# A change to a kernel

A Trainium2 kernel in raw Bass. Each change is traced through the code before it is run; then its result is given, and at the end why.

## The inputs

From the reference program:

~~~python
D_MODEL = 1024
BATCH = 1
SEQ = 512
DEPTH = 2
GRID_W = 64
CTX_LEN = 256
EPS = 1e-6
ADA_SCALE = 0.5
HEAD_DIM = 128
BLOCK = 128
A_Q_HEADS = 8
A_KV_HEADS = 2
A_REP = A_Q_HEADS // A_KV_HEADS
WINDOW = 128
B_Q_HEADS = 8
B_KV_HEADS = 2
B_REP = B_Q_HEADS // B_KV_HEADS
ROPE_THETA = 10000.0
A_Q = A_Q_HEADS * HEAD_DIM
A_KV = A_KV_HEADS * HEAD_DIM
B_Q = B_Q_HEADS * HEAD_DIM
B_KV = B_KV_HEADS * HEAD_DIM
ATTN_SPLITS = [A_Q, A_KV, A_KV, A_Q, B_Q, B_KV, B_KV, B_Q]
ATTN_IN = sum(ATTN_SPLITS)
ATTN_WIDTH = A_Q + B_Q
D_INNER = 2 * D_MODEL
SSM_HEAD_DIM = 64
SSM_HEADS = D_INNER // SSM_HEAD_DIM
SSM_GROUPS = 8
D_STATE = 128
D_CONV = 3
SSM_CHUNK = 128
CONV_DIM = D_INNER + 2 * SSM_GROUPS * D_STATE
SSM_SPLITS = [D_INNER, CONV_DIM, 2 * SSM_HEADS]
SSM_IN = sum(SSM_SPLITS)
kernel_name = "hybrid_ctx_prefix_attn_ssd_backbone"
_drawn_inputs = setup_inputs
def setup_inputs(seed: int = 0) -> dict:
    key = jax.random.key(seed)
    ks = jax.random.split(key, 24)
    na = (DEPTH + 1) // 2
    ns = DEPTH // 2
    nrm = lambda k, shape, scale: jax.random.normal(k, shape, jnp.float32) * scale
    dt0 = jnp.exp(jax.random.uniform(ks[16], (ns, 2, SSM_HEADS), jnp.float32, math.log(1e-3), math.log(1e-1)))
    return {
        "x": nrm(ks[0], (BATCH, SEQ, D_MODEL), 1.0),
        "c": nrm(ks[1], (BATCH, D_MODEL), 1.0),
        "ctx": nrm(ks[2], (BATCH, CTX_LEN, D_MODEL), 1.0),
        "c_ctx": nrm(ks[3], (D_MODEL,), 1.0),
        "w_ada": nrm(ks[4], (DEPTH, D_MODEL, 3 * D_MODEL), ADA_SCALE * D_MODEL ** -0.5),
        "b_ada": nrm(ks[5], (DEPTH, 3 * D_MODEL), 0.01),
        "norm_pre": 1.0 + nrm(ks[6], (DEPTH, D_MODEL), 0.05),
        "norm_post": 1.0 + nrm(ks[7], (DEPTH, D_MODEL), 0.05),
        "attn_w_in": nrm(ks[8], (na, D_MODEL, ATTN_IN), D_MODEL ** -0.5),
        "attn_w_out": nrm(ks[9], (na, ATTN_WIDTH, D_MODEL), ATTN_WIDTH ** -0.5),
        "attn_sink": nrm(ks[10], (na, A_Q_HEADS), 0.5),
        "attn_q_norm": 1.0 + nrm(ks[11], (na, HEAD_DIM), 0.05),
        "attn_k_norm": 1.0 + nrm(ks[12], (na, HEAD_DIM), 0.05),
        "ssm_w_in": nrm(ks[13], (ns, D_MODEL, SSM_IN), D_MODEL ** -0.5),
        "ssm_conv_w": nrm(ks[14], (ns, D_CONV, CONV_DIM), D_CONV ** -0.5),
        "ssm_conv_b": nrm(ks[15], (ns, CONV_DIM), 0.01),
        "ssm_dt_bias": dt0 + jnp.log(-jnp.expm1(-dt0)),
        "ssm_a_log": jnp.log(jax.random.uniform(ks[17], (ns, 2, SSM_HEADS), jnp.float32, 1.0, 16.0)),
        "ssm_d": 1.0 + nrm(ks[18], (ns, SSM_HEADS), 0.1),
        "ssm_norm": 1.0 + nrm(ks[19], (ns, D_INNER), 0.05),
        "ssm_w_out": nrm(ks[20], (ns, D_INNER, D_MODEL), D_INNER ** -0.5),
    }
def setup_inputs(seed=0):
    import zlib
    import numpy as np
    out = dict(_drawn_inputs(seed))
    spreads = {}
    factors = {'b_ada': 2.812,
     'norm_post': 2.793,
     'attn_sink': 8.0,
     'attn_q_norm': 8.0,
     'attn_k_norm': 8.0,
     'ssm_conv_b': 8.0,
     'ssm_d': 4.044,
     'ssm_norm': 4.054}
    for name, (base, spread) in spreads.items():
        noise = np.random.default_rng([zlib.crc32(name.encode()), seed]).standard_normal(out[name].shape)
        drawn = base * np.exp(spread * noise) if base else spread * noise
        out[name] = __import__('jax').numpy.asarray(drawn.astype(out[name].dtype))
    for name, factor in factors.items():
        out[name] = (out[name] * factor).astype(out[name].dtype)
    return out
~~~

## The kernel

This version passes the check below. Parts that the changes do not touch are left out, as marked.

~~~python
import concourse.bass as bass
from concourse import mybir
from contextlib import ExitStack
P = 128
D_MODEL, SEQ, CTX = 1024, 512, 256
TOK = CTX + SEQ
TT = TOK // P
CT = CTX // P
KT = D_MODEL // P
EPS = 1e-6
HEADS = 16
GROUPS = 4
# ... lines 13 to 17 left out
SSM_GROUPS = 8
SSM_HEADS = 32
GH = SSM_HEADS // SSM_GROUPS
HD = 64
GW = GH * HD
LT = SEQ // P
DIRS = 2
# ... lines 25 to 32 left out
R_LOG, R_EA, R_WE, R_DEC, R_D = 0, 4, 8, 13, 18
TAB_ROWS = 19
STEPS = 5
FWD, BWD = (0, 1, 2, 3, 4), (1, 0, 5, 4, 3)
ROWS = {"sink": (0, 8), "a_log": (8, 72), "dt_bias": (72, 136), "d": (136, 168)}
NROWS = 168
def build(nc, io):
    f32, f32r = mybir.dt.float32, mybir.dt.float32r
    ALU, ACT, AX = mybir.AluOpType, mybir.ActivationFunctionType, mybir.AxisListType
    PE_, V_, A_, G_ = nc.tensor, nc.vector, nc.scalar, nc.gpsimd
# ... lines 43 to 50 left out
    def f(ap):
        return ap.bitcast(f32)
# ... lines 53 to 140 left out
    for name, n in (("U", 3 * TOK + SEQ), ("sz", LT * GW), ("E", DIRS * GH * P), ("y1", 2 * GW), ("y2", GW),
                    ("y3", GW), ("yg", GW)):
# ... lines 143 to 146 left out
    with ExitStack() as s:
        rows1 = sbuf(s, "rows1", [P, NROWS - 8])
        TAB = sbuf(s, "TAB", [P, TAB_ROWS, 2 * SSM_HEADS])
        GP = sbuf(s, "GP", [P, TAB_ROWS, DIRS, GH])
# ... lines 151 to 155 left out
        gsel = sbuf(s, "gsel", [P, DIRS, GH], f32r)
# ... lines 157 to 163 left out
        xt = sbuf(s, "xt", [P, TT, GW])
        xthi = sbuf(s, "xthi", [P, LT, GW], f32r)
        xtlo = sbuf(s, "xtlo", [P, LT, GW], f32r)
# ... lines 167 to 170 left out
        xw = sbuf(s, "xw", [P, 2, DIRS * GW])
        xwhi = sbuf(s, "xwhi", [P, 2, DIRS * GW], f32r)
        xwlo = sbuf(s, "xwlo", [P, 2, DIRS * GW], f32r)
        hcur = sbuf(s, "hcur", [P, DIRS * GW])
        hdec = sbuf(s, "hdec", [P, DIRS * GW])
        Hhi = sbuf(s, "Hhi", [P, LT, DIRS, GW], f32r)
        Hlo = sbuf(s, "Hlo", [P, LT, DIRS, GW], f32r)
        Wm = sbuf(s, "Wm", [P, GH * P])
        Mf = sbuf(s, "Mf", [P, GH * P])
        Mhi = sbuf(s, "Mhi", [P, GH * P], f32r)
        Mlo = sbuf(s, "Mlo", [P, GH * P], f32r)
        xD = sbuf(s, "xD", [P, 2, GW])
        thz = sbuf(s, "thz", [P, LT * GW])
        CTH = sbuf(s, "CTH", [P, TOK])
        yss = sbuf(s, "yss", [P, 2])
        ynm = sbuf(s, "ynm", [P, GW])
# ... lines 187 to 204 left out
    s_weight_hi, s_weight_lo, s_weight_used = sem("weight_hi"), sem("weight_lo"), sem("weight_used")
# ... lines 206 to 251 left out
    W_DT = W_OUT0 + 2 * KT
    W_SSM = W_DT + 1
    W_OUT1 = W_SSM + 6 * SSM_GROUPS
    USES_SSM = [n + 2 * KT // NR for n in USES_OUT0]
    TRI_STEPS = 11
    Q_OUT1 = W_OUT1 - W_SSM
# ... lines 258 to 287 left out
    s_group_columns, s_group_rows = sem("group_columns"), sem("group_rows")
    s_sum_rows = sem("sum_rows")
    s_tokens_transposed, s_tokens_out, s_tokens_hi, s_tokens_lo = sem("tokens_transposed"), sem("tokens_out"), sem("tokens_hi"), sem("tokens_lo")
    s_bc_hi, s_bc_lo = sem("bc_hi"), sem("bc_lo")
    s_z_tanh, s_z_silu = sem("z_tanh"), sem("z_silu")
    s_x_weighted, s_x_weighted_hi, s_x_weighted_lo = sem("x_weighted"), sem("x_weighted_hi"), sem("x_weighted_lo")
    s_state_added, s_state_decayed, s_state_new, s_state_hi, s_state_lo = (sem("state_added"), sem("state_decayed"), sem("state_new"), sem("state_hi"),
                                    sem("state_lo"))
    s_log_decays, s_decays, s_decays_summed, s_cb_decayed, s_cb_decayed_hi, s_cb_decayed_lo = (sem("log_decays"), sem("decays"), sem("decays_summed"),
                                             sem("cb_decayed"), sem("cb_decayed_hi"), sem("cb_decayed_lo"))
    s_y_chunk, s_y_off_scaled, s_y_diag_d, s_y_off_sum, s_y_sum = sem("y_chunk"), sem("y_off_scaled"), sem("y_diag_d"), sem("y_off_sum"), sem("y_sum")
    s_x_d, s_y_gated1, s_y_squares, s_y_variance, s_y_rstd, s_y_normed = (sem("x_d"), sem("y_gated1"), sem("y_squares"), sem("y_variance"),
# ... lines 300 to 313 left out
    def bcast2(ap, n):
        return ap.unsqueeze(2).broadcast_to([P, n, 2])
    block = keep.enter_context(nc.Block())
    @block.sync
    def _(sp):
# ... lines 319 to 346 left out
        for g in range(GROUPS + 1):
# ... lines 348 to 353 left out
            for c in range(2):
                u = 2 * g + 2 + c
                if u < 2 * GROUPS + 2:
                    sp.wait_ge(s_weight_lo, u - 1)
# ... lines 358 to 360 left out
        def head_loads(j):
            for c in range(2):
                sp.wait_ge(s_weight_lo, W_HEAD0 + 2 * (j - 1) + c + 1)
# ... lines 364 to 382 left out
        for c in range(2):
            sp.wait_ge(s_weight_lo, W_OUT0 - 2 + c + 1)
# ... lines 385 to 392 left out
        for c in range(NR, 2 * KT):
# ... lines 394 to 397 left out
            sp.wait_ge(s_weight_lo, W_OUT0 + c - NR + 1)
            sp.dma_start(wraw[:, c % NR], io["w_out0"][c]).then_inc(s_raw_weights_loaded[c % NR], 16)
        sp.wait_ge(s_weight_lo, W_OUT0 + 2 * KT)
        sp.dma_start(wraw[:, NR - 1, :, 0:2 * SSM_HEADS], io["w_dt"]).then_inc(s_raw_weights_loaded[NR - 1], 16)
        def tile_load(q, q3):
            sp.wait_ge(s_weight_lo, W_SSM + q - 2 if not (isinstance(q, int) and q < 3) else W_OUT0 + 2 * KT - 3 + q)
# ... lines 404 to 407 left out
        for t in range(LT):
            sp.dma_start(io["x1_spill"][t], X1[:, CT + t, :]).then_inc(s_x1_stored, 16)
# ... lines 410 to 426 left out
        def out1_load(c):
            if c < NR - 1:
                sp.wait_ge(s_weight_lo, W_OUT1 - 2 + c)
            elif c == NR - 1:
                sp.wait_ge(s_weight_lo, W_DT + 1)
            else:
                sp.wait_ge(s_weight_lo, W_OUT1 + c - NR + 1)
# ... lines 434 to 446 left out
    def window(b, banded):
        if b < CT:
            lo = hi = 0
        elif banded:
            lo, hi = max(0, b - CT - 1), min(LT, b - CT + 2)
# ... lines 452 to 478 left out
    def _(act):
# ... lines 480 to 720 left out
        A_.activation(TAB[:, R_EA:R_EA + LT, :], cF[:, CT:TT, :], ACT.Exp)
        for i in range(STEPS):
            A_.activation(TAB[:, R_DEC + i, 0:SSM_HEADS], cT[:, FWD[i], 0:SSM_HEADS], ACT.Exp)
            last = A_.activation(TAB[:, R_DEC + i, SSM_HEADS:H2_], cT[:, BWD[i], SSM_HEADS:H2_], ACT.Exp)
# ... lines 725 to 751 left out
        def squares(g, c):
            act.wait_ge(s_y_gated1, LT * g + c + 1)
            A_.activation(y1[:, 0:GW], yg, ACT.Square, accum_out=yss[:, 0:1]).then_inc(s_y_squares, 1)
# ... lines 755 to 766 left out
        def decays(g, c):
# ... lines 768 to 770 left out
            for d in range(DIRS):
                for h in range(GH):
                    x = slice((d * GH + h) * P, (d * GH + h + 1) * P)
                    last = A_.activation(E[:, x], psT[:, x], ACT.Exp, bias=GP[:, R_LOG + c, d, h:h + 1])
            last.then_inc(s_decays, 1)
        def weighted_hi(g, i):
            act.wait_ge(s_x_weighted, STEPS * g + i + 1)
            A_.activation(xwhi[:, i % 2], xw[:, i % 2], ACT.Copy).then_inc(s_x_weighted_hi, 1)
# ... lines 779 to 783 left out
        def ssd(g, last):
            G = g + 1
            ps = psT[:, 0:TOK].rearrange("p (t d) -> p t d", t=TT)
            for i in range(3):
                act.wait_ge(s_tokens_transposed, 3 * g + i + 1)
                A_.activation(xt[:, :, i * P:(i + 1) * P] if i < 2 else bthi[:], ps, ACT.Copy).then_inc(s_tokens_out, 1)
            act.wait_ge(s_tokens_out, 3 * g + 2)
            A_.activation(xthi[:], xt[:, CT:TT, :], ACT.Copy).then_inc(s_tokens_hi, 1)
# ... lines 792 to 801 left out
            act.wait_ge(s_group_columns, g + 1)
            decays(g, 0)
            for i in range(STEPS):
                if i + 2 < STEPS:
                    act.wait_ge(s_state_added, STEPS * g + i + 1)
                    weighted_hi(g, i + 2)
                if i:
                    act.wait_ge(s_state_new, STEPS * g + i + 1)
                    A_.activation(Hhi[:, i - 1, 0, :], hcur[:, 0:GW], ACT.Copy)
                    A_.activation(Hhi[:, LT - i, 1, :], hcur[:, GW:2 * GW], ACT.Copy).then_inc(s_state_hi, 1)
# ... lines 812 to 892 left out
    def _(dve):
# ... lines 894 to 920 left out
        for k in range(KT):
# ... lines 922 to 924 left out
            V_.tensor_tensor(hlo[:, k, :], HS0[:, k % 2, :], f(hhi[:, k, :]), ALU.subtract).then_inc(s_h_lo, 1)
# ... lines 926 to 954 left out
        for g in range(GROUPS):
# ... lines 956 to 966 left out
            V_.tensor_tensor(Vlo[:, :, vals], psT[:, 0:TOK].rearrange("p (t d) -> p t d", t=TT),
                             f(Vhi[:, :, vals]), ALU.subtract).then_inc(s_v_lo, 1)
# ... lines 969 to 973 left out
            V_.tensor_tensor(Klo[:, g, :], QR[:], f(Khi[:, g, :]), ALU.subtract).then_inc(s_q_lo, 1)
# ... lines 975 to 982 left out
        def attention(r, last):
            for s in range(SLOTS + 3):
# ... lines 985 to 1022 left out
                if 1 <= s <= SLOTS:
# ... lines 1024 to 1027 left out
                    V_.tensor_tensor(PTlo[:, a // P:TT, q], psT[:, a:TOK].rearrange("p (t q) -> p t q", q=P),
                                     f(PThi[:, a // P:TT, q]), ALU.subtract).then_inc(s_probs_t_lo, 1)
# ... lines 1030 to 1060 left out
        for k in range(HEADS):
            dve.wait_ge(s_y_hi, k + 1)
            V_.tensor_tensor(Ylo[:, k, :], Yraw[:, k % 2, :], f(Yhi[:, k, :]), ALU.subtract).then_inc(s_y_lo, 1)
# ... lines 1064 to 1093 left out
        for t in range(TT):
            out_scaled(0, t, Yo, grow[:, int(t < CT), :])
# ... lines 1096 to 1104 left out
        for k in range(KT):
            dve.wait_ge(s_h_scaled, KT + k + 1)
            V_.tensor_copy(h1hi[:, k, :], HS1[:, k % 2, :]).then_inc(s_h_hi, 1)
            dve.wait_ge(s_h_hi, KT + k + 1)
            V_.tensor_tensor(h1lo[:, k, :], HS1[:, k % 2, :], f(h1hi[:, k, :]), ALU.subtract).then_inc(s_h_lo, 1)
        dve.wait_ge(s_h_lo, KT + KT)
        V_.tensor_scalar(convh[:], cols[:, COLS["conv_w"][0]:COLS["conv_b"][1]], 0.5, None, ALU.mult).then_inc(s_halved_columns, 1)
        V_.tensor_scalar(normh[:], col("ssm_norm", 0, 16), 0.5, None, ALU.mult).then_inc(s_halved_columns, 1)
        def group_taps(g):
            at = convh[:].rearrange("p (j b g) -> p j b g", j=4, b=4)
            V_.tensor_copy(gtap[:, :, 0:2], convh[:].rearrange("p (j b) -> p j b", j=4)[:, :, ds(2 * g, 2)])
            V_.tensor_copy(gtap[:, :, 2:4], at[:, :, 2:4, ds(g, 1)].rearrange("p j b g -> p j (b g)")).then_inc(s_halved_columns, 1)
        dve.wait_ge(s_halved_columns, 2)
        group_taps(0)
        H2_ = 2 * SSM_HEADS
        def outer_taps(g, i, u, ps, n, mid, step, done, k):
            dve.wait_ge(mid, k + 1)
            V_.scalar_tensor_tensor(u[:, 1:n], ps[:, 0:n - 1], tap(0, i), u[:, 1:n], ALU.mult, ALU.add).then_inc(step, 1)
            dve.wait_ge(step, k + 1)
            V_.scalar_tensor_tensor(u[:, 0:n - 1], ps[:, 1:n], tap(2, i), u[:, 0:n - 1], ALU.mult,
                                    ALU.add).then_inc(done, 1)
        def taps_ctx(g, i):
            outer_taps(g, i, U[i], psC, CTX, s_conv_mid_ctx, s_conv_ctx_step, s_conv_ctx, 3 * g + i)
        def taps_lat(g, i):
            outer_taps(g, i, lat(U[i], i), psL[i % 2], SEQ, s_conv_mid_lat, s_conv_lat_step, s_conv_lat, 4 * g + i)
        def silu(g, i):
            dve.wait_ge(s_conv_tanh, 4 * g + i + 1)
            V_.scalar_tensor_tensor(U[i], CTH[:, 0:SEQ if i == 3 else TOK], 1.0, U[i], ALU.add, ALU.mult).then_inc(s_conv_done, 1)
        def rows_b(ap):
            return ap.unsqueeze(1).broadcast_to([P, TT, H2_])
        dve.wait_ge(s_rows_loaded, 16)
        dve.wait_ge(s_x1_stored, 16 * LT)
        dve.wait_ge(s_dt_projected, 2)
        V_.tensor_tensor(dt_x, psT[:, 0:TT * H2_].rearrange("p (t h) -> p t h", t=TT), rows_b(rows1[:, H2_:2 * H2_]),
                         ALU.add).then_inc(s_dt_step, 1)
        dve.wait_ge(s_dt_step, 1)
        V_.scalar_tensor_tensor(dt_nx, dt_x, -1.0, dt_x, ALU.mult, ALU.min).then_inc(s_dt_step, 1)
        dve.wait_ge(s_dt_step, 3)
        V_.tensor_scalar(dt_u, dt_e, 1.0, None, ALU.add).then_inc(s_dt_step, 1)
        dve.wait_ge(s_dt_step, 5)
        V_.scalar_tensor_tensor(dt_e, dt_u, -1.0, dt_e, ALU.add, ALU.subtract).then_inc(s_dt_correction, 1)
        V_.reciprocal(dt_nx, dt_u).then_inc(s_dt_correction, 1)
        dve.wait_ge(s_dt_correction, 2)
        V_.tensor_tensor(dt_e, dt_e, dt_nx, ALU.mult).then_inc(s_dt_correction, 1)
        dve.wait_ge(s_dt_correction, 3)
        V_.tensor_tensor(dt_l, dt_l, dt_e, ALU.subtract).then_inc(s_dt_correction, 1)
        dve.wait_ge(s_dt_correction, 4)
        V_.scalar_tensor_tensor(dt_x, dt_x, 0.0, dt_l, ALU.max, ALU.add).then_inc(s_dt_correction, 1)
        dve.wait_ge(s_dt_correction, 5)
        dve.wait_ge(s_dt_step, 6)
        V_.tensor_scalar(dt_u, dt_x, 1e-37, None, ALU.max)
        V_.tensor_copy(TAB[:, R_D, 0:SSM_HEADS], rows1[:, 2 * H2_:2 * H2_ + SSM_HEADS])
        V_.memset(TAB[:, R_D, SSM_HEADS:H2_], 0.0)
        V_.scalar_tensor_tensor(dt_a, dt_x, -1.0, rows_b(rows1[:, 0:H2_]), ALU.mult, ALU.mult).then_inc(s_a_split, 1)
        dve.wait_ge(s_a_split, 2)
        V_.tensor_tensor(alo[:], dt_a, f(ahi[:]), ALU.subtract).then_inc(s_a_split, 1)
        taps_ctx(0, 0)
        dve.wait_ge(s_running_sums, 2)
        V_.tensor_tensor(dt_nx, psS[:, 0:TT * H2_].rearrange("p (t h) -> p t h", t=TT), acu[:],
                         ALU.subtract).then_inc(s_running_sums, 1)
        dve.wait_ge(s_dt_step, 7)
        V_.tensor_tensor(TAB[:, R_LOG:R_LOG + LT, :], dt_u[:, CT:TT, :], acu[:, CT:TT, :], ALU.subtract)
        dve.wait_ge(s_running_sums, 4)
        for i in range(STEPS):
            V_.tensor_tensor(TAB[:, R_WE + i, 0:SSM_HEADS], dt_l[:, FWD[i], 0:SSM_HEADS], dt_x[:, FWD[i], 0:SSM_HEADS],
                             ALU.mult)
            last = V_.tensor_tensor(TAB[:, R_WE + i, SSM_HEADS:H2_], dt_l[:, BWD[i], SSM_HEADS:H2_],
                                    dt_x[:, BWD[i], SSM_HEADS:H2_], ALU.mult)
        last.then_inc(s_running_sums, 1)
        for i in range(4):
            if 0 < i < 3:
                taps_ctx(0, i)
            taps_lat(0, i)
            silu(0, i)
            if i == 1:
                dve.wait_ge(s_sum_rows, 2)
                V_.tensor_tensor(cumT[H2_:2 * H2_, :], psT[0:H2_, 0:SEQ], f(cumT[0:H2_, :]), ALU.subtract).then_inc(s_sum_rows, 1)
        def variance1(g, c):
            dve.wait_ge(s_y_squares, LT * g + c + 1)
            V_.tensor_scalar(yvv[:, 0:1], yss[:, 0:1], 0.25 / GW, EPS, ALU.mult, ALU.add).then_inc(s_y_variance, 1)
        def by_head(ap, n):
            return ap.rearrange("p (h x) -> p h x", x=n)
        def per_head(ap, d0, d1, n):
            return ap.rearrange("p d h -> p (d h)")[:, d0 * GH:d1 * GH].unsqueeze(2).broadcast_to([P, (d1 - d0) * GH, n])
        dve.wait_ge(s_running_sums, 5)
        def weighted_lo(g, i):
            dve.wait_ge(s_x_weighted_hi, STEPS * g + i + 1)
            V_.tensor_tensor(xwlo[:, i % 2], xw[:, i % 2], f(xwhi[:, i % 2]), ALU.subtract).then_inc(s_x_weighted_lo, 1)
        def decay_sum(g, c):
            dve.wait_ge(s_decays, LT * g + c + 1)
            V_.tensor_tensor(Wm[:], E[:, 0:GH * P], E[:, GH * P:2 * GH * P], ALU.add).then_inc(s_decays_summed, 1)
        def cb_times(g, c):
            dve.wait_ge(s_decays_summed, LT * g + c + 1)
            dve.wait_ge(s_cb_done, LT * g + c + 1)
            V_.tensor_tensor(by_head(Mf[:], P), by_head(Wm[:], P),
                             ybank[1][:, 0:P].unsqueeze(1).broadcast_to([P, GH, P]), ALU.mult).then_inc(s_cb_decayed, 1)
# ... lines 1201 to 1206 stand in the diff
        def ssd(g, last):
            G = g + 1
            w = W_SSM + 6 + 6 * g
            dve.wait_ge(s_triangles, TRI_STEPS + 1)
            if not last:
# ... lines 1212 to 1223 stand in the diff
            if not last:
                ssm_weight_lo(w, 1, 0)
            dve.wait_ge(s_z_tanh, g + 1)
            V_.scalar_tensor_tensor(sz, thz[:], 1.0, psS[:, :], ALU.add, ALU.mult).then_inc(s_z_silu, 1)
            dve.wait_ge(s_group_columns, g + 1)
            for i in range(STEPS):
                if i:
                    dve.wait_ge(s_state_new, STEPS * g + i)
                    V_.tensor_tensor(by_head(hdec[:], HD), by_head(hcur[:], HD), per_head(GP[:, R_DEC + i], 0, DIRS, HD),
                                     ALU.mult).then_inc(s_state_decayed, 1)
                    dve.wait_ge(s_state_decayed, (STEPS - 1) * g + i)
                dve.wait_ge(s_state_added, STEPS * g + i + 1)
                if i == 0:
# ... lines 1237 to 1246 stand in the diff
                if i == 2:
                    if not last:
                        ssm_weight_lo(w + 1, 0, 1)
                    else:
                        for c in range(2):
                            ssm_weight_lo(W_OUT1 + c, (W_OUT1 + c) % 2, c)
                    cb_lo(g, 0)
                if i == 3 and not last:
                    taps_ctx(G, 0)
            if not last:
# ... lines 1257 to 1264 stand in the diff
                dve.wait_ge(s_x_d, n + 1)
                dve.wait_ge(s_y_chunk, n + 1)
                V_.tensor_tensor(y2, ybank[1][:, P:P + GW], xD[:, c % 2], ALU.add).then_inc(s_y_diag_d, 1)
                dve.wait_ge(s_y_off_done, n + 1)
                V_.tensor_tensor(by_head(y1, HD), by_head(ybank[0], HD), per_head(GP[:, R_EA + c], 0, DIRS, HD),
                                 ALU.mult).then_inc(s_y_off_scaled, 1)
                if c < LT - 1:
                    cb_times(g, c + 1)
                dve.wait_ge(s_y_off_scaled, n + 1)
                V_.tensor_tensor(y3, y1[:, 0:GW], y1[:, GW:2 * GW], ALU.add).then_inc(s_y_off_sum, 1)
                if c < LT - 1:
                    cb_lo(g, c + 1)
                dve.wait_ge(s_y_off_sum, n + 1)
                V_.tensor_tensor(y2, y2, y3, ALU.add).then_inc(s_y_sum, 1)
                dve.wait_ge(s_y_sum, n + 1)
                if c:
                    dve.wait_ge(s_y_normed, n)
# ... lines 1282 to 1287 stand in the diff
                if c == 1 and not last:
                    taps_lat(G, 1)
                    ssm_weight_lo(w + 3, 0, 0)
                if c == 2 and not last:
                    silu(G, 1)
                    taps_ctx(G, 2)
                if c == 3 and not last:
                    ssm_weight_lo(w + 4, 1, 1)
            if not last:
                taps_lat(G, 2)
                silu(G, 2)
                taps_lat(G, 3)
                silu(G, 3)
                ssm_weight_lo(w + 5, 0, 2)
        with dve.Fori(0, SSM_GROUPS - 1) as g:
            ssd(g, False)
        ssd(SSM_GROUPS - 1, True)
        for k in range(HEADS):
            dve.wait_ge(s_y_hi, HEADS + k + 1)
            V_.tensor_tensor(Y1lo[:, k, :], Y1raw[:, k % 2, :], f(Y1hi[:, k, :]), ALU.subtract).then_inc(s_y_lo, 1)
            if k == 7:
                for j in range(KT):
                    V_.tensor_scalar(dg1[:, j, :], ident[:], gcolx[:, 1, j, 0:1], None, ALU.mult).then_inc(s_gate1_diag, 1)
        out_first_half(1, Yo1)
        dve.wait_ge(s_gate1_rows_out, 1)
        dve.wait_ge(s_x1_reloaded, 16 * LT)
        out_variance(1, 0)
        for t in range(LT):
            out_scaled(1, t, Yo1, grow1[:])
            if t < LT - 1:
                out_variance(1, t + 1)
            out_added(1, t, X2, Yo1)
    @block.gpsimd
    def _(pool):
        G_.memset(half[:], -0.5).then_inc(s_y_stored, STORED)
        G_.memset(ones[:], 1.0).then_inc(s_constants_made, 1)
        G_.memset(ident[:], 0.0).then_inc(s_constants_made, 1)
        G_.memset(nothing[:], 0.0).then_inc(s_y1_stored, 16)
        pool.wait_ge(s_constants_made, 2)
        G_.affine_select(out=ident[:], in_=ident[:], compare_op=ALU.not_equal, fill=1.0, base=0,
                         pattern=[[-1, P]], channel_multiplier=1).then_inc(s_constants_made, 1)
        pool.wait_ge(s_constants_made, 3)
        G_.tensor_copy(identr[:], ident[:]).then_inc(s_constants_made, 1)
        def inv_sqrt(dst, src, n, done):
            G_.tensor_tensor(dst, src, half[:, 0:n], ALU.pow).then_inc(done, 1)
        def weight_lo(w, par, slot):
            pool.wait_ge(s_weight_hi, w + 1)
            G_.tensor_tensor(wlo[:, par], wraw[:, slot], f(whi[:, par]), ALU.subtract).then_inc(s_weight_lo, 1)
        def modulation(tile0, tile1):
            for n in range(2 * tile0, 2 * tile1):
                if n % 3 != 2:
                    continue
                j, (place, loaded, count) = n // 3, ada_slot(n // 2)
                pool.wait_ge(loaded, count)
                if j >= 2:
                    pool.wait_ge(s_modulation_product_summed, j - 1)
                G_.tensor_tensor(products[j % 2], place, csilu[:, n % 2, :], ALU.mult).then_inc(s_modulation_product, 1)
        pool.wait_ge(s_y_stored, STORED)
        pool.wait_ge(s_silu_c_step, 2)
        modulation(0, ADA_EARLY // 2 + 2)
        pool.wait_ge(s_variance, 1)
        inv_sqrt(rstd[:, 0, 0:TT], vvar[:, 0, 0:TT], TT, s_rstd)
        modulation(ADA_EARLY // 2 + 2, ADA_EARLY)
        weight_lo(0, 0, 0)
        weight_lo(1, 1, 1)
        pool.wait_ge(s_h_lo, KT)
        for m in range(2):
            sign = 1 - 2 * m
            G_.memset(T2[:, m * P:(m + 1) * P], 0.0).then_inc(s_band_masks, 1)
            pool.wait_ge(s_band_masks, 3 * m + 1)
            G_.affine_select(out=T2[:, m * P:(m + 1) * P], in_=T2[:, m * P:(m + 1) * P], compare_op=ALU.is_ge,
                             fill=MASKED, base=0, pattern=[[sign, P]], channel_multiplier=-sign).then_inc(s_band_masks, 1)
            pool.wait_ge(s_band_masks, 3 * m + 2)
            G_.tensor_copy(maskr[:, m, :], T2[:, m * P:(m + 1) * P]).then_inc(s_band_masks, 1)
        def qk_rstd(u, par):
            pool.wait_ge(s_qk_variance, u + 1)
            inv_sqrt(rq[:, par, :], vq[:], TT, s_qk_rstd)
        def q_lo(e, par):
            pool.wait_ge(s_q_hi, e + 1)
            G_.tensor_tensor(Qlo[:, par, :], QR[:], f(Qhi[:, par, :]), ALU.subtract).then_inc(s_q_lo, 1)
        modulation(ADA_EARLY, ADA_EARLY + LATE_AHEAD)
        for g in range(GROUPS):
            cut = ADA_EARLY + LATE_START[g] + LATE_SHARE[g][0]
            weight_lo(2 * g + 2, 0, 0)
            weight_lo(2 * g + 3, 1, 1)
            modulation(ADA_EARLY + LATE_START[g], cut)
            if g >= 2:
                qk_rstd(g - 2, g % 2)
            modulation(cut, ADA_EARLY + LATE_START[g + 1])
        q_lo(GROUPS, 0)
        for c in range(2):
            weight_lo(W_HEAD0 + 2 + c, c, c)
        def attention(r, last):
            for s in range(SLOTS + 3):
                n = SLOTS * r + s
                skip = lambda hs: hs is None or (last and hs == GROUPS - 1)
                if s < SLOTS and s % BLOCKS in (0, 2):
                    hs, v = s // BLOCKS, s % BLOCKS // 2
                    j = 2 * GROUPS * r + 2 * hs + v
                    if v == 0:
                        pool.wait_ge(s_raw_weights_loaded[2 + hs % 2], 16 * (USES_LAST[hs % 2] + hs // 2 + 1) + 16 * 2 * r)
                    pool.wait_ge(s_modulation_product_summed, POOL_LATE + j)
                    G_.tensor_tensor(product0[:], wraw[:, 2 + hs % 2].rearrange("p a b -> p (a b)"), csilu[:, v, :],
                                     ALU.mult).then_inc(s_modulation_product, 1)
                if not skip(hs := due(s, 4, 5)):
                    q_lo(GROUPS + GROUPS * r + hs + 1, (hs + 1) % 2)
                if not skip(hs := due(s, 5, 6)) and (hs + 1) % GROUPS >= 2:
                    qk_rstd(2 * r + hs + 1, (hs + 1) % 2)
                if not skip(hs := due(s, 4, 5)):
                    weight_lo(W_HEAD0 + 2 * (GROUPS * r + hs + 2), 0, 0)
                if not skip(hs := due(s, 7, 8)):
                    weight_lo(W_HEAD0 + 2 * (GROUPS * r + hs + 2) + 1, 1, 1)
        with pool.Fori(0, HEADS // GROUPS - 1) as r:
            attention(r, False)
        attention(HEADS // GROUPS - 1, True)
        for w in range(W_OUT0 + 2, W_OUT0 + 2 * KT):
            weight_lo(w, w % 2, (w - W_OUT0) % NR)
        def out_rstd(layer):
            for t in range(OUT_TILES[layer]):
                pool.wait_ge(s_variance, OUT_VAR[layer] + t + 2)
                inv_sqrt(rstd[:, 1 + 2 * layer, t:t + 1], vvar[:, 1 + 2 * layer, t:t + 1], 1, s_rstd)
        out_rstd(0)
        for b, (t0, t1) in enumerate(NORM_BATCHES):
            pool.wait_ge(s_variance, TT + 3 + b)
            inv_sqrt(rstd[:, 2, t0:t1], vvar[:, 2, t0:t1], t1 - t0, s_rstd)
        H2_ = 2 * SSM_HEADS
        pool.wait_ge(s_weight_hi, W_DT + 1)
        G_.tensor_tensor(wlo[:, 0, :, 0:H2_], wraw[:, NR - 1, :, 0:H2_], f(whi[:, 0, :, 0:H2_]),
                         ALU.subtract).then_inc(s_weight_lo, 1)
        weight_lo(W_SSM, 1, 0)
        pool.wait_ge(s_h_lo, KT + KT)
        G_.tensor_copy(onesr[:], ones[:]).then_inc(s_triangles, 1)
        tri = xt[:, 0, 0:P]
        n = 1
        for d in range(DIRS):
            sign = 1 - 2 * d
            for base, fill, dst in ((ones[:], 0.0, trir[:, d, :]), (None, MASKED, negr[:, d, :])):
                if base is None:
                    pool.wait_ge(s_triangles, n)
                    G_.memset(tri, 0.0).then_inc(s_triangles, 1)
                    n += 1
                    base = tri
                pool.wait_ge(s_triangles, n)
                G_.affine_select(out=tri, in_=base, compare_op=ALU.is_ge, fill=fill, base=0, pattern=[[sign, P]],
                                 channel_multiplier=-sign).then_inc(s_triangles, 1)
                pool.wait_ge(s_triangles, n + 1)
                G_.tensor_copy(dst, tri).then_inc(s_triangles, 1)
                n += 2
        G_.tensor_tensor(eye2[:], ident[:, 0:H2_], ident[:, H2_:2 * H2_], ALU.add).then_inc(s_triangles, 1)
        for q in range(1, 6):
            weight_lo(W_SSM + q, (W_SSM + q) % 2, q % 3)
        def by_head(ap, n):
            return ap.rearrange("p (h x) -> p h x", x=n)
# ... lines 1441 to 1480 stand in the diff
        for c in range(2, 2 * KT):
            weight_lo(W_OUT1 + c, (W_OUT1 + c) % 2, c % NR)
        out_rstd(1)
    @block.tensor
    def _(pe):
        def mm3(out, a_hi, a_lo, b_hi, b_lo, start, stop):
            PE_.matmul(out, a_hi, b_hi, start=start, stop=False, skip_group_check=True)
            PE_.matmul(out, a_hi, b_lo, start=False, stop=False, skip_group_check=True)
            return PE_.matmul(out, a_lo, b_hi, start=False, stop=stop, skip_group_check=True)
        pe.wait_ge(s_constants_made, 4)
        pe.wait_ge(s_x_normed, TT)
        for k in range(KT):
            ps = (psS, psT)[k % 2]
            if k >= 2:
                pe.wait_ge(s_h_scaled, k - 1)
            for t in range(TT):
                last = PE_.transpose(ps[:, t * P:(t + 1) * P], X0[:, t, k * P:(k + 1) * P], ident[:])
            last.then_inc(s_x_transposed, 1)
        def project(e, kind, part, k0, k1, w, done):
            par = kind
            toks = slice(0, CTX) if part == 0 else slice(CTX, TOK)
            out = psC[:, 0:CTX] if part == 0 else psL[kind][:, :]
            for i in range(k0, k1):
                k, m = divmod(i, 3)
                if m == 0 and kind == 0 and part == 0 and isinstance(e, int) and e == 0:
                    pe.wait_ge(s_h_lo, k + 1)
                a = (whi, whi, wlo)[m][:, par, k, :]
                b = (hhi, hlo, hhi)[m][:, k, toks]
                last = PE_.matmul(out, a, b, start=i == 0, stop=i == 3 * KT - 1, skip_group_check=True)
                if i == 3 * KT - 1:
                    last.then_inc(done, 1)
        def ctx_bank_free(e, kind):
            if kind == 0:
                if isinstance(e, int) and e <= GROUPS:
                    if e:
                        pe.wait_ge(s_tanh_ctx, e)
                else:
                    pe.wait_ge(s_gate_ctx, e - GROUPS)
            else:
                pe.wait_ge(s_q_ctx_evacuated, e + 1)
        def lat_bank_free(e, kind):
            if kind == 0:
                if not (isinstance(e, int) and e == 0):
                    pe.wait_ge(s_q_lat_evacuated, e)
            elif isinstance(e, int) and e <= GROUPS:
                if e:
                    pe.wait_ge(s_tanh_lat, e)
            else:
                pe.wait_ge(s_gate_lat, e - GROUPS)
        def tile_ready(w):
            pe.wait_ge(s_weight_hi, w + 1)
            pe.wait_ge(s_weight_lo, w + 1)
        def project_tile(e, kind, w):
            tile_ready(w)
            ctx_bank_free(e, kind)
            project(e, kind, 0, 0, 3 * KT, w, (s_q_ctx_proj, s_g_ctx_proj)[kind])
            lat_bank_free(e, kind)
            project(e, kind, 1, 0, 3 * KT, w, (s_q_lat_proj, s_g_lat_proj)[kind])
        def square_sums(u, e, pairs=None):
            pe.wait_ge(s_q_lat_evacuated, e + 1)
            if not (isinstance(u, int) and u == 0):
                pe.wait_ge(s_qk_variance, u)
            if pairs is not None:
                pe.wait_ge(s_y_gated, pairs)
            for t in range(TT):
                last = PE_.matmul(psV[:, t:t + 1], SQ[:, t * P:(t + 1) * P], ones[:, 0:1],
                                  start=True, stop=True, skip_group_check=True)
            last.then_inc(s_qk_square_sums, 1)
        def finish_kv(g):
            if g >= 2:
                square_sums(g - 2, g)
            pe.wait_ge(s_tanh_lat, g + 1)
            if g >= 1:
                pe.wait_ge(s_v_lo, g)
            if g >= 3:
                pe.wait_ge(s_k_normed, g - 2)
            for t in range(TT):
                last = PE_.transpose(psT[:, t * P:(t + 1) * P], TH[:, t * P:(t + 1) * P], ident[:])
            last.then_inc(s_v_transposed, 1)
            if g >= 2:
# ... lines 1561 to 1571 left out
        def scores(r, s):
# ... lines 1573 to 1581 left out
            if hi > lo:
                keys = slice(CTX + lo * P, CTX + hi * P)
                i = b - CT
# ... lines 1585 to 1601 left out
        def values(r, pair):
# ... lines 1603 to 1609 left out
            todo = [(c, SEQ // P + c, 0, 2) for c in range(CT)]
            if q:
# ... lines 1612 to 1614 left out
                for kt in range(min(lo0, lo1), max(hi0, hi1)):
                    in0, in1 = lo0 <= kt < hi0, lo1 <= kt < hi1
                    if in0 and in1 and slot(kt, lo0, a0) == slot(kt, lo1, a1):
                        todo.append((CT + kt, slot(kt, lo0, a0), 0, 2))
                    else:
                        if in0:
                            todo.append((CT + kt, slot(kt, lo0, a0), 0, 1))
                        if in1:
                            todo.append((CT + kt, slot(kt, lo1, a1), 1, 2))
# ... lines 1624 to 1762 left out
        for i in range(4):
            for part in range(2):
                if i == 3 and part == 0:
                    continue
                tile_start(0, i, part, W_SSM + i, True)
                if i == 1 and part == 1:
                    pe.wait_ge(s_running_sums, 2)
                project1(0, i, part, 0, 3 * KT, (W_SSM + i) % 2)
                if i == 0 and part == 1:
                    running_sums()
                if i == 1 and part == 1:
                    pe.wait_ge(s_dt_step, 1)
                    for t in range(LT):
                        last = PE_.transpose(psT[0:H2_, t * P:(t + 1) * P], acu[:, CT + t, :], ident[:])
                    last.then_inc(s_sum_rows, 1)
        pe.wait_ge(s_sum_rows, 3)
        def ssd(g, last_group):
            G = g + 1
            def tokens(i):
                pe.wait_ge(s_conv_done, 4 * g + i + 1)
                if i:
                    pe.wait_ge(s_tokens_out, 3 * g + i)
# ... lines 1785 to 1787 left out
            def z(half, cs):
                for c in cs:
                    q = slice((CT + c) * P, (CT + c + 1) * P)
                    for kk in range(KT // 2):
# ... lines 1792 to 1795 left out
                        last = mm3(psS[:, c * GW:(c + 1) * GW], h1hi[:, k, q], h1lo[:, k, q], wh, wl,
                                   k == 0 and c % 2 == 0, k == KT - 1)
                return last
            def next_part(p):
# ... lines 1800 to 1802 left out
                if p % 2 == 0:
                    tile_start(G, i, part, W_SSM + 6 + 6 * g + i, False)
                project1(G, i, part, 12 * (p % 2), 12 * (p % 2) + 12, (1, 0, 1, 0)[i])
            def log_decays(c):
# ... lines 1807 to 1811 left out
                for d in range(DIRS):
                    bank = psT[:, d * 512:(d + 1) * 512]
                    PE_.matmul(bank, identr[:], negr[:, d, :].unsqueeze(1).broadcast_to([P, GH, P]), start=True,
                               stop=False, skip_group_check=True)
                    for h in range(GH):
                        last = PE_.matmul(bank[:, h * P:(h + 1) * P], gsel[:, d, h:h + 1].broadcast_to([P, P]),
# ... lines 1818 to 1823 left out
            tile_ready(W_SSM + 4 + 6 * g)
# ... lines 1825 to 1829 left out
            tile_ready(W_SSM + 5 + 6 * g)
# ... lines 1831 to 1836 left out
            for i in range(STEPS):
                pe.wait_ge(s_x_weighted_lo, STEPS * g + i + 1)
                if i:
                    pe.wait_ge(s_state_new, STEPS * g + i)
                for d, u in ((0, FWD[i]), (1, BWD[i])):
                    x = slice(d * GW, (d + 1) * GW)
# ... lines 1843 to 1848 left out
            next_part(STEPS)
            pe.wait_ge(s_tokens_lo, g + 1)
            for c in range(LT):
                n = LT * g + c
                pe.wait_ge(s_cb_decayed_lo, n + 1)
                for h in range(GH):
                    x, m = slice(h * HD, (h + 1) * HD), slice(h * P, (h + 1) * P)
                    last = mm3(ybank[1][:, P + h * HD:P + (h + 1) * HD], Mhi[:, m], Mlo[:, m], xthi[:, c, x],
                               xtlo[:, c, x], True, True)
                last.then_inc(s_y_chunk, 1)
                if c == 0:
                    pe.wait_ge(s_state_new, STEPS * (g + 1))
                    pe.wait_ge(s_state_lo, LT * (g + 1))
# ... lines 1862 to 1864 left out
                mm3(ybank[0], bfhi[:, 1, q], bflo[:, 1, q], Hhi[:, c].rearrange("p d x -> p (d x)"),
                    Hlo[:, c].rearrange("p d x -> p (d x)"), True, True).then_inc(s_y_off_done, 1)
                next_part(6 + 2 * c)
                if c < LT - 1:
                    pe.wait_ge(s_y_diag_d, n + 1)
# ... lines 1870 to 1982 left out
~~~

## The check

Each version is built for the chip and then run in the instruction-level simulator with its race detector on. The run must end, and the outputs must be finite and agree with the reference within bounds. A version can fail by a data race, a semaphore race, a deadlock, NaN or inf, wrong values, a read of memory that it has not written, or a refusal by the build. The simulator fills memory that was never written with NaN and refuses most reads of bytes that still belong to an earlier tile. The race detector takes semaphore waits and drains, with what follows from them, as order. Queue order serves between TensorE's matmuls and transposes, except in the row-tile case below; on another engine it does not order a compute instruction's write after an earlier compute instruction's read, whatever the distance. It also counts as data races, when nothing orders them, two engines on one PSUM bank and 32-partition quadrant, reads included; two matmuls from different row tiles of one tiling mode into one bank and quadrant; and two Pool instructions in which different Q7 cores both read or both write the same 16 partitions, the cores being counted from each operand's start partition. A wait on an engine's compute instruction covers its earlier compute instructions. Most reads of SBUF or PSUM bytes last written under another tensor's name are refused, padding included.

## Change 1, to the kernel above

~~~diff
--- before.py
+++ after.py
@@ -1201,6 +1201,25 @@
         def cb_lo(g, c):
             dve.wait_ge(s_cb_decayed_hi, LT * g + c + 1)
             V_.tensor_tensor(Mlo[:], Mf[:], f(Mhi[:]), ALU.subtract).then_inc(s_cb_decayed_lo, 1)
+        def heads(ap):
+            return ap.unsqueeze(2).broadcast_to([P, GH, HD])
+        def times_d(g, c):
+            if c >= 2:
+                dve.wait_ge(s_y_diag_d, LT * g + c - 1)
+            V_.tensor_tensor(by_head(xD[:, c % 2], HD), by_head(xt[:, CT + c, :], HD), heads(GP[:, R_D, 0, :]),
+                             ALU.mult).then_inc(s_x_d, 1)
+        def weighted(g, i):
+            if i >= 2:
+                dve.wait_ge(s_x_weighted_lo, STEPS * g + i - 1)
+            for d, u in ((0, FWD[i]), (1, BWD[i])):
+                done = V_.tensor_tensor(by_head(xw[:, i % 2, d * GW:(d + 1) * GW], HD), by_head(xt[:, u, :], HD),
+                                        heads(GP[:, R_WE + i, d, :]), ALU.mult)
+            done.then_inc(s_x_weighted, 1)
+        def state_lo(g, i):
+            dve.wait_ge(s_state_hi, LT * g + i)
+            V_.tensor_tensor(Hlo[:, i - 1, 0, :], hcur[:, 0:GW], f(Hhi[:, i - 1, 0, :]), ALU.subtract)
+            V_.tensor_tensor(Hlo[:, LT - i, 1, :], hcur[:, GW:2 * GW], f(Hhi[:, LT - i, 1, :]),
+                             ALU.subtract).then_inc(s_state_lo, 1)
         def ssm_weight_lo(w, par, slot):
             dve.wait_ge(s_weight_hi, w + 1)
             V_.tensor_tensor(wlo[:, par], wraw[:, slot], f(whi[:, par]), ALU.subtract).then_inc(s_weight_lo, 1)
@@ -1212,12 +1231,18 @@
                 group_taps(G)
             V_.tensor_copy(GP[:], TAB[:].rearrange("p r (d h) -> p r d h", d=DIRS)[:, :, :, ds(GH * g, GH)]).then_inc(s_group_columns, 1)
             V_.tensor_copy(gsel[:], eye2[:].rearrange("p (d h) -> p d h", d=DIRS)[:, :, ds(GH * g, GH)]).then_inc(s_group_rows, 1)
+            dve.wait_ge(s_group_columns, g + 1)
+            dve.wait_ge(s_tokens_out, 3 * g + 2)
+            weighted(g, 0)
+            weighted(g, 1)
             dve.wait_ge(s_tokens_hi, g + 1)
             V_.tensor_tensor(xtlo[:], xt[:, CT:TT, :], f(xthi[:]), ALU.subtract).then_inc(s_tokens_lo, 1)
             dve.wait_ge(s_tokens_out, 3 * g + 3)
             V_.tensor_tensor(btlo[:], psT[:, 0:TOK].rearrange("p (t d) -> p t d", t=TT), f(bthi[:]), ALU.subtract).then_inc(s_b_tokens_lo, 1)
             weighted_lo(g, 0)
             weighted_lo(g, 1)
+            weighted(g, 2)
+            weighted(g, 3)
             dve.wait_ge(s_bc_hi, g + 1)
             V_.tensor_tensor(bflo[:, 0, :], U[2][:, CTX:TOK], f(bfhi[:, 0, :]), ALU.subtract)
             V_.tensor_tensor(bflo[:, 1, :], U[3], f(bfhi[:, 1, :]), ALU.subtract).then_inc(s_bc_lo, 1)
@@ -1237,10 +1262,13 @@
                     V_.tensor_copy(hcur[:], ybank[0]).then_inc(s_state_new, 1)
                 else:
                     if i > 1:
+                        state_lo(g, i - 1)
                         dve.wait_ge(s_state_lo, LT * g + i - 1)
                     V_.tensor_tensor(hcur[:], hdec[:], ybank[0], ALU.add).then_inc(s_state_new, 1)
                 if i + 2 < STEPS:
                     weighted_lo(g, i + 2)
+                if i == 0:
+                    weighted(g, 4)
                 if i == 0:
                     decay_sum(g, 0)
                     cb_times(g, 0)
@@ -1257,8 +1285,10 @@
                 taps_lat(G, 0)
                 taps_ctx(G, 1)
                 ssm_weight_lo(w + 2, 1, 2)
+            state_lo(g, STEPS - 1)
             dve.wait_ge(s_y1_stored, 16 * g + 16)
             decay_sum(g, 1)
+            times_d(g, 0)
             V_.tensor_copy(gnorm[:], normh[:, ds(2 * g, 2)]).then_inc(s_group_norm_columns, 1)
             for c in range(LT):
                 n = LT * g + c
@@ -1282,6 +1312,8 @@
                 V_.tensor_tensor(yg, y2, sz[:, c * GW:(c + 1) * GW], ALU.mult).then_inc(s_y_gated1, 1)
                 if c < LT - 2:
                     decay_sum(g, c + 2)
+                if c < LT - 1:
+                    times_d(g, c + 1)
                 variance1(g, c)
                 if c == 0 and not last:
                     silu(G, 0)
@@ -1441,40 +1473,10 @@
         def per_head(ap, n):
             return ap.unsqueeze(2).broadcast_to([P, ap.shape[1], n])
         def ssd(g, last):
-            pool.wait_ge(s_group_columns, g + 1)
-            pool.wait_ge(s_tokens_out, 3 * g + 2)
-            weighted(g, 0)
-            weighted(g, 1)
-            weighted(g, 2)
-            weighted(g, 3)
-            weighted(g, 4)
-            for i in range(1, STEPS):
-                state_lo(g, i)
             for c in range(LT):
                 n = LT * g + c
-                if c == 0:
-                    times_d(g, 0)
-                if c < LT - 1:
-                    times_d(g, c + 1)
                 pool.wait_ge(s_y_variance, n + 1)
                 inv_sqrt(yrs[:, 0:1], yvv[:, 0:1], 1, s_y_rstd)
-        def times_d(g, c):
-            if c >= 2:
-                pool.wait_ge(s_y_diag_d, LT * g + c - 1)
-            G_.tensor_tensor(by_head(xD[:, c % 2], HD), by_head(xt[:, CT + c, :], HD), per_head(GP[:, R_D, 0, :], HD),
-                             ALU.mult).then_inc(s_x_d, 1)
-        def weighted(g, i):
-            if i >= 2:
-                pool.wait_ge(s_x_weighted_lo, STEPS * g + i - 1)
-            for d, u in ((0, FWD[i]), (1, BWD[i])):
-                done = G_.tensor_tensor(by_head(xw[:, i % 2, d * GW:(d + 1) * GW], HD), by_head(xt[:, u, :], HD),
-                                        per_head(GP[:, R_WE + i, d, :], HD), ALU.mult)
-            done.then_inc(s_x_weighted, 1)
-        def state_lo(g, i):
-            pool.wait_ge(s_state_hi, LT * g + i)
-            G_.tensor_tensor(Hlo[:, i - 1, 0, :], hcur[:, 0:GW], f(Hhi[:, i - 1, 0, :]), ALU.subtract)
-            G_.tensor_tensor(Hlo[:, LT - i, 1, :], hcur[:, GW:2 * GW], f(Hhi[:, LT - i, 1, :]),
-                             ALU.subtract).then_inc(s_state_lo, 1)
         with pool.Fori(0, SSM_GROUPS - 1) as g:
             ssd(g, False)
         ssd(SSM_GROUPS - 1, True)
~~~

### Trace

1. The hunks, in order.
   - DVE gains `heads`, `times_d`, `weighted`, `state_lo` (xD, xw, Hlo; s_x_d, s_x_weighted, s_state_lo).
   - At group start it gains waits on s_group_columns and s_tokens_out, then `weighted` 0 and 1, and later 2 and 3.
   - In the step loop it gains `state_lo(g, i - 1)` for i > 1, and `weighted(g, 4)` at i = 0.
   - After the loop it gains `state_lo(g, STEPS - 1)` and `times_d(g, 0)`.
   - In the chunk loop it gains `times_d(g, c + 1)`.
   - Pool loses all of these with their waits and keeps only `inv_sqrt`.

2. Operands. `heads(GP[:, R_D, 0, :])` goes from [128,4] to [128,4,64], and `by_head(xt[:, CT + c, :], HD)` is [128,4,64]. GP has 19 rows; R_WE + i is 8 to 12 and R_D is 18. Hlo slots for i = 1..4 are 0..3 in direction 0 and 3..0 in direction 1. Everything is SBUF, starts at partition 0 and is fp32 or an f32r output, a form that DVE already uses for its other lo splits. The Trainium skill's VectorE page ties its two-input hang to inputs that start in different quadrants; all inputs here start in quadrant 0. `by_head` is defined in the DVE block before any call.

3. Is GP ready for `weighted(g, 0)`? GP is written on DVE with s_group_columns, and the new `dve.wait_ge(s_group_columns, g + 1)` stands before the read. `dve.wait_ge(s_tokens_out, 3 * g + 2)` covers both ACT copies into xt. TAB's R_WE rows were finished under s_running_sums 5, which is awaited. The reads are ordered.

4. Reuse of xw. `weighted(g, 2)` writes slot 0 after s_x_weighted_lo ≥ 5g+1. That increment is `weighted_lo(g, 0)`, which itself waited for ACT's `weighted_hi`, so both readers are done. `weighted(g, 3)` needs 5g+2, given by `weighted_lo(g, 1)` just before. `weighted(g, 4)` needs 5g+3, from `weighted_lo(g, 2)`, printed immediately before it. Every self-wait is satisfied by an earlier instruction on the same queue.

5. Does `weighted(g+1, 0)`, which has no slot wait, overwrite slot 0 while `weighted_lo(g, 4)` reads it? PE's step 4 waits for s_x_weighted_lo ≥ 5g+5 and then yields s_state_added 5g+5, which DVE waits for. Slot 1's last reader, `weighted_lo(g, 3)`, is earlier still. The chain holds across groups.

6. Could `weighted_lo(g, 2)` starve? ACT at i = 0 waits for s_state_added 5g+1, then `weighted_hi(g, 2)` needs s_x_weighted 5g+3. `weighted(g, 2)` was issued before the step loop. At i = 1, `weighted_hi(g, 3)` needs 5g+4, also issued before it. At i = 2, `weighted_hi(g, 4)` needs 5g+5, issued at DVE i = 0. PE steps 0 and 1 need s_x_weighted_lo 5g+1 and 5g+2, given before the loop. No cycle in the printed lines.

7. `state_lo` by hand.
   - At i = 2, DVE has waited for s_state_new 5g+2, so hcur from step 1 is complete. `state_lo(g, 1)` waits for s_state_hi 4g+1, which ACT gives at its i = 1 after s_state_new 5g+2.
   - It then increments s_state_lo to 4g+1, and the next wait, `LT * g + i - 1` = 4g+1, covers the hcur reads before the add overwrites hcur.
   - At i = 3 and 4 the values are 4g+2 and 4g+3.
   - After the loop, `state_lo(g, 4)` needs s_state_hi 4g+4, given after s_state_new 5g+5. That wait also covers the last hcur add.
   Ordering is complete within a group.

8. The next group's first write of hcur follows `state_lo(g, 4)` on one queue, and the check does not take queue order there. PE waits for `s_state_lo, LT * (g + 1)` before the ybank[0] product, that product raises s_y_off_done, and DVE waits for it in each chunk. So hcur's read is complete. The same s_y_off_done waits put PE's reads of Hlo before the next group's writes. ACT's next Hhi writes follow a later s_state_new, which covers DVE's earlier Hhi reads.

9. Does placing `state_lo(g, 4)` behind `taps_lat(G, 0)`, `taps_ctx(G, 1)` and the weight split close a cycle? PE blocks on s_state_lo 4(g+1) only after `next_part(STEPS)` and chunk 0's diagonal products. By `i * 3` tiles of halves, parts 0 to 5 hold tile 0's two halves and tile 1's context half, assuming the ctx, lat order of the first-group loop. Those are the projections that these taps need. Weight w+2 shares parity 1 with tile 0, whose use ended at part 3. ACT's place for these stages is left out; nothing printed makes them depend on `state_lo(g, 4)`. PE's diagonal for chunk 0 needs `cb_lo(g, 0)`, issued at DVE i = 2. The printed lines leave this point open-ended but not blocked.

10. Step 9's "`i * 3` tiles" is a loose wording: the call `project1(G, i, part, 12 * (p % 2), ...)` gives two values of p per tile part, which yields the same count of parts 0 to 5.

11. `times_d`. `times_d(g, 0)` precedes the chunk loop and `times_d(g, c + 1)` comes at the end of chunk c, so s_x_d is 4g+c+1 when chunk c waits for it. At c = 1, `times_d(g, 2)` waits for s_y_diag_d 4g+1, raised in chunk 0; at c = 2, `times_d(g, 3)` waits for 4g+2, raised in chunk 1. For c = 0 and 1 of a new group, the previous readers of xD precede instructions whose s_y_off_scaled and s_y_sum were awaited, and a wait covers earlier instructions of that engine.

12. Who orders ACT's next xt write after `times_d(g, 3)`? ACT's `squares(g, 3)` waits for s_y_gated1 4g+4, raised by a DVE instruction later than `times_d(g, 3)`. `variance1(g, 3)` needs those squares, and the next group's DVE work comes after that, so ACT has passed it. GP's next overwrite follows DVE's `s_x_d, n + 1` wait of chunk 3, which covers that read of GP and the `weighted` reads.

13. Waits removed from Pool. `inv_sqrt` rewrites yrs after s_y_variance n+1. DVE reaches that after `s_y_normed, n` for c > 0; none of the removed waits is later than this one. At the end, Pool's increments of s_weight_lo for W_OUT1 + 2 onward follow s_y_variance 32, which comes after DVE's increments for W_OUT1 and W_OUT1 + 1, so two engines do not race on that count. s_x_weighted, s_state_lo and s_x_d now each have DVE as their only printed incrementer.

14. Weighing. No value changes: the operations and operands are the same on another engine. The riskiest new accesses are the hcur reads in `state_lo`, closed inside the group by `dve.wait_ge(s_state_lo, LT * g + i - 1)` and across groups by PE's wait on s_state_lo and DVE's on s_y_off_done. The remaining doubt is a cycle through ACT's unprinted order. The forecast is a pass.

Verdict before the run: it passes the check (chance of passing: 88 in 100).

### Result

The version failed with a semaphore race.

~~~text
SemaphoreRace: DVE (I-3565) increments semaphore 113:weight_lo from 63 to 64 and is not ordered after SP (I-364)'s wait for it >= 63, which can be met by Pool (I-4434) (incremented it to 63) and also by this update: on hardware the wait may pass after either.
~~~

## Trying a fix

DVE's increment of weight_lo from 63 to 64 is unordered after SP's wait for 63, and after Pool's increment to 63. Pool's `weight_lo(W_SSM + q, ...)` ends at q = 5; DVE's first is `ssm_weight_lo(w, 1, 0)`, `w = W_SSM + 6`. These are the 63 and 64 if W_SSM is 57, likely; SP's wait is then likely `tile_load`'s at q = 8. Before the change Pool issued `weighted(0, 0)` after that split, and s_x_weighted carried the order through ACT's `weighted_hi` to DVE's `weighted_lo`. Moving `weighted` to DVE cut this; DVE's own wait covers only s_weight_hi. While both raise this count, a repair must put Pool's increment before DVE's. A wait for w there suffices: later splits follow it, and the return to Pool at W_OUT1 + 2 follows s_y_variance.

~~~diff
--- before.py
+++ after.py
@@ -1248,4 +1248,5 @@
             V_.tensor_tensor(bflo[:, 1, :], U[3], f(bfhi[:, 1, :]), ALU.subtract).then_inc(s_bc_lo, 1)
             if not last:
+                dve.wait_ge(s_weight_lo, w)
                 ssm_weight_lo(w, 1, 0)
             dve.wait_ge(s_z_tanh, g + 1)
~~~

At g = 0 the new wait needs W_SSM + 6, Pool's last increment; each group adds six, so later groups need only DVE's own earlier ones. DVE's increment then follows those that SP's wait counted. A cycle is unlikely: before the change DVE reached this line only after Pool's split too, through `weighted_lo(g, 0)`. The remaining risk is another order that Pool's removed work carried into left-out lines, hidden behind this first message. A pass is expected. Chance of passing: 85 in 100.

The patched version passed the check.

The pass confirms that the wait orders DVE's increment behind Pool's; it was not run on a chip. The patch cures the fault. It gives up DVE's freedom to start that split before Pool's tile is done; in later groups DVE's own increments meet the wait. The forecast's "Pool's last increment" is false: Pool raises s_weight_lo again from `W_OUT1 + 2`. With W_SSM = 57, worked out below, `tile_load` at q = 8 is the only printed SP wait on s_weight_lo that comes to 63.

## Why change 1 failed

A later increment of a counted semaphore is safe when it is ordered after the wait, or after the increments which that wait counted. This one was ordered after neither. `s_triangles` at 12 covers Pool only up to `eye2`, before its loop over the weight tiles.

The printed lines fix W_SSM. `weight_lo(W_HEAD0 + 2 + c, c, c)` follows Pool's tiles up to `2 * g + 3` = 9, so W_HEAD0 is 8; two tiles for each of 16 heads give W_OUT0 = 40, then W_DT = 56 and W_SSM = 57.

A chip could be harmed (not run). Pool's last tile of that loop reads slot 2 of wraw, and q = 8 loads the same slot, so an early load could overwrite bytes still being read. PE's `tile_ready(W_SSM + 5 + 6 * g)` could also pass before wlo is written.

The trace in hindsight. Step 13 went wrong. It weighed "Waits removed from Pool" against the reuse of yrs, and checked s_weight_lo only at the end, where Pool takes over from DVE. The opposite handoff, at the start of the first group, was not visited. Step 14 inherited the gap: it named only a cycle as the remaining doubt.

Of the removed block's increments, step 13 asked only which engine raises them now, not what order they had carried for Pool's earlier instructions. Step 6 traced the chain from `weighted` through `weighted_hi` to `weighted_lo`, but only for starvation. Listing who increments s_weight_lo, and asking what `TRI_STEPS + 1` = 12 covers, would have shown the gap.

Step 9's "`i * 3` tiles" matches no printed code, and step 10 mends it: in the order that step 9 assumes, tile 0's two token ranges and tile 1's context range are three ranges in two halves each, parts 0 to 5.

To carry over. When work moves off an engine, list what its increments carried as order for that engine's earlier instructions. Then recheck every semaphore that this engine and another raise in turn, at each handoff in both directions.
